# A change to a kernel

A Trainium2 kernel in Tile for eight cores. Each change is traced through the code before it is run; then its result is given, and at the end why.

## The inputs

From the reference program:

~~~python
D_MODEL = 1024
BATCH = 1
SEQ = 512
DEPTH = 1
DA_HEADS = 8
DA_DK = 64
DA_DV = 2 * DA_DK
Q_BLOCK = 128
ML_HEADS = 4
ML_DK = 128
ML_DV = 256
ML_CHUNK = 128
CONV_K = 4
PEER_HEADS = 8
PEER_TOPK = 16
N_KEYS = 128
N_EXPERTS = N_KEYS * N_KEYS
PEER_DKEY = 128
PEER_CHUNK = 128
DA_QK_W = DA_HEADS * 2 * DA_DK
DA_V_W = DA_HEADS * DA_DV
ML_QK_W = ML_HEADS * ML_DK
ML_V_W = ML_HEADS * ML_DV
IN_SIZES = (DA_QK_W, DA_QK_W, DA_V_W, ML_QK_W, ML_QK_W, ML_V_W, ML_V_W,
            ML_HEADS, ML_HEADS, D_MODEL, D_MODEL)
IN_W = sum(IN_SIZES)
ALPHA = (2 * DEPTH) ** 0.25
BETA = (8 * DEPTH) ** -0.25
LN_EPS = 1e-5
kernel_name = "hybrid_diffattn_mlstm_peer_deepnorm_adaln"
~~~

The reference program's inputs, by name, type and shape, before any split over the cores:

~~~text
x: bfloat16 [1, 512, 1024]
c: bfloat16 [1, 1024]
w_ada: bfloat16 [1, 1024, 6144]
b_ada: bfloat16 [1, 6144]
w_in: bfloat16 [1, 1024, 8200]
b_if: bfloat16 [1, 2, 4]
conv_w: bfloat16 [1, 4, 1024]
conv_b: bfloat16 [1, 1024]
da_lambda: bfloat16 [1, 4, 64]
da_subln_g: bfloat16 [1, 128]
ml_norm_g: bfloat16 [1, 1024]
w_br_attn: bfloat16 [1, 1024, 1024]
w_br_mlstm: bfloat16 [1, 1024, 1024]
w_out: bfloat16 [1, 1024, 1024]
ln1_g: bfloat16 [1, 1024]
ln1_b: bfloat16 [1, 1024]
peer_wq: bfloat16 [1, 1024, 1024]
peer_keys: bfloat16 [1, 2, 128, 64]
peer_u: bfloat16 [1, 16384, 1024]
peer_v: bfloat16 [1, 16384, 1024]
ln2_g: bfloat16 [1, 1024]
ln2_b: bfloat16 [1, 1024]
~~~

## The kernel

This version passes the check below. Parts that the changes do not touch are left out, as marked.

~~~python
import math
import numpy as np
import ml_dtypes
import concourse.bass as bass
from concourse import mybir
F32 = mybir.dt.float32
BF = mybir.dt.bfloat16
U32 = mybir.dt.uint32
A = mybir.ActivationFunctionType
O = mybir.AluOpType
X = mybir.AxisListType.X
DBG = None
T = 512
D = 1024
G8 = [list(range(8))]
AX = ("core_a", "core_b", "hbm")
ALPHA = 2.0 ** 0.25
EPS = 1e-5
NEG = -1.0e30
OFF = dict(daq=0, dak=1024, dav=2048, mlq=3072, mlk=3584, mlv=4096, mlo=5120,
           mli=6144, mlf=6148, ga=6152, gm=7176)
def input_shard_spec():
    return {
        "peer_u": (None, AX, None),
        "peer_v": (None, AX, None),
    }
def _consts():
    i = np.arange(128)
    eye = np.eye(128, dtype=np.float32)
# ... lines 30 to 39 left out
CAND = [(0, 16), (1, 8), (2, 5), (3, 4), (4, 3), (5, 2), (6, 2), (7, 2)] + [(j, 1) for j in range(8, 16)]
def kernel(tc, ins, outs):
    nc = tc.nc
    V, S, P, PE = nc.vector, nc.scalar, nc.gpsimd, nc.tensor
    out = outs[0]
    def dump(name, ap):
        if DBG is None:
            return
        t = nc.dram_tensor("dbg_" + name, list(ap.shape), ap.dtype)
        nc.sync.dma_start(t[tuple(slice(None) for _ in ap.shape)], ap)
        DBG["dbg_" + name] = 1
# ... lines 51 to 54 left out
    pid = nc.sync.partition_id()
    head = pid // 2
    other = pid + 1 - (pid % 2) * 2
    mm_i = [0]
    SYNC = mybir.DependencyInfo(mybir.DependencyClass.Sync, mybir.DependencyReason.DATA)
    bulk = []
    def load(dst, src, lag=4):
        d = nc.sync.dma_start(out=dst, in_=src)
        if len(bulk) >= lag:
            tc.add_manual_dep(d.ins, bulk[-lag].ins.name, SYNC, reason="bound the queue")
        bulk.append(d)
    def evac(dst, src):
        mm_i[0] += 1
        if mm_i[0] % 2:
            S.copy(dst, src)
        else:
            V.tensor_copy(dst, src)
    def gather(dst, src, pat="R p f -> S p R f"):
        with tc.collective(replica_groups=G8, shared_outs=[dst], sems=1) as cc:
            (recv,) = cc.sems
            inc = cc.remote_dma_broadcast_einops(dst, src, remote_sem=recv, repeat=pat)
            cc.wait_inc(recv, inc, acquire=[dst])
    def a2a(dst, src, pat="R P S F -> S P R F"):
        with tc.collective(replica_groups=G8, shared_outs=[dst], sems=1) as cc:
            (recv,) = cc.sems
            inc = cc.remote_dma_broadcast_einops(dst, src, remote_sem=recv, rearrange=pat)
            cc.wait_inc(recv, inc, acquire=[dst])
    with (
        tc.sbuf_pool(name="keep", bufs=1) as kp,
        tc.sbuf_pool(name="w16p", bufs=4) as w16p,
        tc.psum_pool(name="psm", bufs=4) as psm,
        tc.psum_pool(name="pst", bufs=2) as pst,
        tc.psum_pool(name="pss", bufs=2) as pss,
        tc.tile_pool(name="drm", bufs=1, space=bass.MemoryType.DRAM) as drm,
    ):
        def mm_t(bf=False):
            return psm.tile([128, 1024], BF, name="mm") if bf else psm.tile([128, 512], F32, name="mm")
        def tr_t():
            return pst.tile([128, 1024], BF, name="tr")
        def sm_t():
            return pss.tile([128, 512], F32, name="sm")
        cb = kp.tile([128, 384], BF, name="cb")
        cf = kp.tile([128, 384], F32, name="cf")
        cint = kp.tile([128, 178], U32, name="cint")
        cvec = kp.tile([128, 8], BF, name="cvec")
        onesb = kp.tile([1, 512], BF, name="onesb")
        negb = kp.tile([1, 128], BF, name="negb")
        onesf = kp.tile([128, 128], F32, name="onesf")
        mhalf = kp.tile([128, 8], F32, name="mhalf")
# ... lines 104 to 108 left out
        V.memset(mhalf[:], -0.5)
        ident, maskN, maskT = (cb[:, i * 128:(i + 1) * 128] for i in range(3))
        identf, triu, pairf = (cf[:, i * 128:(i + 1) * 128] for i in range(3))
        iota7 = cint[:, 0:128]
        code50 = cint[:, 128:178]
        def rsqrt(dst, src):
            P.tensor_tensor(dst, src, mhalf[0:src.shape[0], 0:src.shape[1]], op=O.pow)
        with tc.sbuf_pool(name="ph1", bufs=1) as p1, tc.sbuf_pool(name="ph1b", bufs=2) as p1b:
            wada_src = ins["w_ada"][0].rearrange("(p k) n -> p k n", p=128)
            wada1 = p1.tile([128, 8, 256], BF, name="wada1")
            nc.sync.dma_start(out=wada1[:], in_=wada_src[:, :, bass.ds(pid * 256, 256)])
            bada = p1.tile([6, 128], BF, name="bada")
            nc.sync.dma_start(out=bada[0:2, :], in_=ins["b_ada"][0, bass.ds(pid * 256, 256)].rearrange("(j p) -> j p", p=128))
            nc.sync.dma_start(out=bada[2:6, :], in_=ins["b_ada"][0, bass.ds(pid * 512 + 2048, 512)].rearrange("(j p) -> j p", p=128))
            xs = p1.tile([128, 4, D], BF, name="xs")
            for tb in range(4):
                nc.sync.dma_start(out=xs[:, tb], in_=ins["x"][0, tb * 128:(tb + 1) * 128, :])
            nc.scalar.dma_start(out=cf[:], in_=cf_d[:, :])
            win = ins["w_in"][0].rearrange("(k p) n -> p k n", p=128)
            wn = p1.tile([128, 8, 386], BF, name="wn")
            load(wn[:, :, 0:128], win[:, :, bass.ds(pid * 128 + OFF["mlv"], 128)])
            load(wn[:, :, 128:256], win[:, :, bass.ds(other * 128 + OFF["mlv"], 128)])
            load(wn[:, :, 256:384], win[:, :, bass.ds(pid * 128 + OFF["dav"], 128)])
            with nc.allow_non_contiguous_dma(reason="gate columns"):
                load(wn[:, :, 384:385], win[:, :, bass.ds(head + OFF["mli"], 1)])
                load(wn[:, :, 385:386], win[:, :, bass.ds(head + OFF["mlf"], 1)])
            wt = {}
            def load_w(nm, idx):
                wt[nm] = p1.tile([128, 8, 128], BF, name="w_" + nm)
                load(wt[nm][:], win[:, :, bass.ds(idx * 128 + OFF[nm], 128)])
            load_w("daq", pid)
            load_w("dak", pid)
            cwr = p1.tile([4, 256], BF, name="cwr")
            load(cwr[:, 0:128], ins["conv_w"][0, :, bass.ds(head * 128, 128)])
            load(cwr[:, 128:256], ins["conv_w"][0, :, bass.ds(head * 128 + 512, 128)])
            cbr = p1.tile([1, 256], BF, name="cbr")
            load(cbr[:, 0:128], ins["conv_b"][:, bass.ds(head * 128, 128)])
            load(cbr[:, 128:256], ins["conv_b"][:, bass.ds(head * 128 + 512, 128)])
            bif = p1.tile([128, 2], BF, name="bif")
            load(bif[:, 0:1], ins["b_if"][0, 0:1, bass.ds(head, 1)].partition_broadcast(128))
            load(bif[:, 1:2], ins["b_if"][0, 1:2, bass.ds(head, 1)].partition_broadcast(128))
            lamt = p1.tile([128, 256], BF, name="lamt")
            load(lamt[:], ins["da_lambda"][0].rearrange("a b -> (a b)").partition_broadcast(128))
            grow = p1.tile([2, 128], BF, name="grow")
# ... lines 153 to 159 left out
            cf32 = p1.tile([128, 8], F32, name="cf32")
            th = p1.tile([128, 8], F32, name="cth")
# ... lines 162 to 165 left out
            shl = p1.tile([128, 8, 2], BF, name="shl")
            V.tensor_copy(shl[:, :, 0], th[:])
            V.tensor_sub(shl[:, :, 1], th[:], shl[:, :, 0])
            def ada(w, nj, j0, nm):
                modp = sm_t()
                for j in range(nj):
                    for k in range(8):
                        PE.matmul(modp[:, 2 * j:2 * j + 2], lhsT=w[:, k, j * 128:(j + 1) * 128], rhs=shl[:, k, :],
                                  start=(k == 0), stop=(k == 7))
                PE.matmul(modp[:, 16:16 + nj], lhsT=bada[:], rhs=ident[0:6, j0:j0 + nj], start=True, stop=True)
                modc = p1.tile([128, nj], F32, name=nm + "c")
                mv = modp[:, 0:2 * nj].rearrange("p (j h) -> p j h", h=2)
                V.reduce_sum(modc[:], mv, axis=X)
                V.tensor_add(modc[:], modc[:], modp[:, 16:16 + nj])
                modall = kp.tile([128, 8, nj], F32, name=nm)
                gather(modall[:], modc[:])
                return modall[:].rearrange("p r j -> p (r j)")
            mod1 = ada(wada1, 2, 0, "mod1")
            sc1p = kp.tile([128, 8], F32, name="sc1p")
            V.tensor_scalar_add(sc1p[:], mod1[:, 8:16], 1.0)
            xh = xs
            for tb in range(4):
                st = p1b.tile([128, 2, 6], F32, name="st")
                for hh in range(2):
                    V.bn_stats(st[:, hh, :], xs[:, tb, hh * 512:(hh + 1) * 512])
                ag = p1b.tile([128, 2], F32, name="ag")
                V.bn_aggr(ag[:], st[:].rearrange("p a b -> p (a b)"))
                rs = p1b.tile([128, 1], F32, name="rs")
# ... lines 194 to 196 left out
            hT = p1.tile([128, 8, T], BF, name="hT")
# ... lines 198 to 205 left out
            for k in range(8):
# ... lines 207 to 209 left out
                else:
                    V.tensor_scalar(hT[:, k, :], src, sc1p[:, k:k + 1], mod1[:, k:k + 1], op0=O.mult, op1=O.add)
            wada2 = p1.tile([128, 8, 512], BF, name="xs")
            for hh in range(2):
                load(wada2[:, hh * 4:(hh + 1) * 4], wada_src[:, hh * 4:(hh + 1) * 4, bass.ds(pid * 512 + 2048, 512)])
            cw_ps = sm_t()
            PE.matmul(cw_ps[:, 0:4], lhsT=cwr[:, 0:128], rhs=ident[0:4, 0:4], start=True, stop=True)
            PE.matmul(cw_ps[:, 4:8], lhsT=cwr[:, 128:256], rhs=ident[0:4, 0:4], start=True, stop=True)
            PE.matmul(cw_ps[:, 8:10], lhsT=grow[:], rhs=ident[0:2, 0:2], start=True, stop=True)
            cwc = p1.tile([128, 10], F32, name="cwc")
            V.tensor_copy(cwc[:], cw_ps[:, 0:10])
            gml = p1.tile([128, 2], F32, name="gml")
            V.tensor_scalar_mul(gml[:, 0:1], cwc[:, 8:9], 0.5)
            V.tensor_scalar_mul(gml[:, 1:2], cwc[:, 9:10], 0.8)
            dg = p1.tile([128, 8, 128], BF, name="dg")
            for j in range(8):
                V.tensor_scalar_mul(dg[:, j, :], ident, cwc[:, j:j + 1])
            biff = p1.tile([128, 2], F32, name="biff")
            V.tensor_copy(biff[:], bif[:])
            lp = p1.tile([128, 2], F32, name="lp")
            ljunk = p1.tile([128, 2, 64], F32, name="ljunk")
# ... lines 231 to 233 left out
            nlam = p1.tile([128, 1], F32, name="nlam")
            lpe = p1.tile([128, 2], F32, name="lpe")
            S.activation(lpe[:], lp[:], A.Exp)
            V.scalar_tensor_tensor(nlam[:], lpe[:, 1:2], -0.2, lpe[:, 0:1], op0=O.add, op1=O.subtract)
            def zT(nm):
                ps = mm_t()
                for k in range(8):
                    PE.matmul(ps[:], lhsT=wt[nm][:, k, :], rhs=hT[:, k, :], start=(k == 0), stop=(k == 7))
                return ps
            vml = p1.tile([128, 4, 257], BF, name="vml")
            vda = p1.tile([128, 4, 128], BF, name="vda")
            gif = p1.tile([128, 2, 4], F32, name="gif")
            V.memset(vml[:, :, 256:257], 1.0)
            for tb in range(4):
                ps = mm_t()
                for k in range(8):
                    PE.matmul(ps[:, 0:386], lhsT=hT[:, k, tb * 128:(tb + 1) * 128], rhs=wn[:, k, :], start=(k == 0), stop=(k == 7))
                V.tensor_add(gif[:, :, tb], ps[:, 384:386], biff[:])
                S.copy(vml[:, tb, 0:256], ps[:, 0:256])
                V.tensor_copy(vda[:, tb, :], ps[:, 256:384])
            gi, gf = gif[:, 0, :], gif[:, 1, :]
            ab = p1.tile([128, 4], F32, name="ab")
# ... lines 256 to 258 left out
            lf = p1.tile([128, 4], F32, name="lf")
            V.scalar_tensor_tensor(lf[:], gf, 0.0, ab[:], op0=O.min, op1=O.subtract)
            ex = p1.tile([128, 4], F32, name="ex")
# ... lines 262 to 266 left out
            cc_ = p1.tile([128, 4], F32, name="cc_")
            V.tensor_sub(cc_[:], gi, cum[:, 0:4])
            crow = sm_t()
            for tb in range(4):
                PE.matmul(crow[0:1, tb * 128:(tb + 1) * 128], lhsT=cc_[:, tb:tb + 1], rhs=identf, start=True, stop=True)
            crs = p1.tile([1, 512], F32, name="crs")
            S.copy(crs[:], crow[0:1, :])
            Mr = p1.tile([1, 512], F32, name="Mr")
            V.tensor_tensor_scan(Mr[:], crs[:], crs[:], 0.0, op0=O.max, op1=O.max)
            Mhl = p1.tile([1, 2, 512], BF, name="Mhl")
            V.tensor_copy(Mhl[:, 0, :], Mr[:])
            V.tensor_sub(Mhl[:, 1, :], Mr[:], Mhl[:, 0, :])
            bsb = p1.tile([128, 4], F32, name="bsb")
            V.tensor_sub(bsb[:], gi, cc_[:])
            qT = p1.tile([128, 512], BF, name="qT")
            kT = p1.tile([128, 512], BF, name="kT")
# ... lines 283 to 286 left out
            yaT = p1.tile([128, 8, 64], BF, name="yaT")
            ymT = p1.tile([128, 8, 64], BF, name="ymT")
            ssq = p1.tile([128, 8], F32, name="ssq")
            s0s = p1.tile([128, 4], F32, name="s0s")
            oda = sm_t()
            for qb in range(4):
                n = 128 * (qb + 1)
                pr, sm1 = [], None
                for m in range(2):
# ... lines 296 to 298 left out
                    mx = p1b.tile([128, 1], F32, name=f"mx{m}")
                    V.tensor_reduce(mx[:], sc[:, 0:n], axis=X, op=O.max, negate=True)
                    p = p1b.tile([128, 512], F32, name=f"p{m}")
                    if m == 0:
                        acc = s0s[:, qb:qb + 1]
                    else:
                        sm1 = p1b.tile([128, 1], F32, name="sm1")
# ... lines 306 to 310 left out
                a = p1b.tile([128, 512], BF, name="a")
# ... lines 312 to 315 left out
                aT = p1b.tile([128, 512], BF, name="aT")
# ... lines 317 to 319 left out
                junk = p1b.tile([128, 256], BF, name="junk")
                S.activation(junk[:, 0:128], oda[:, qb * 128:(qb + 1) * 128], A.Square, accum_out=ssq[:, qb:qb + 1])
            qkT = {}
            for nm, ci in [("mlq", 0), ("mlk", 1)]:
                ps = zT(nm)
                pre = p1.tile([128, 515], BF, name="pre_" + nm)
                V.memset(pre[:, 0:3], 0.0)
# ... lines 327 to 331 left out
                tq = p1b.tile([128, 512], F32, name="E")
                S.activation(tq[:], cv[:], A.Tanh, scale=0.5)
                qkT[nm] = p1.tile([128, 512], BF, name="T_" + nm)
# ... lines 335 to 344 left out
            emt = p1.tile([128, 4], F32, name="emt")
            V.tensor_add(emt[:], bsb[:], cum[:, 8:12])
            S.activation(emt[:], emt[:], A.Exp, scale=-1.0)
            PT = p1.tile([128, 4, 512], BF, name="PT")
            for j in range(4):
                E = p1b.tile([128, 512], F32, name="E")
# ... lines 351 to 357 left out
            sa = p1.tile([128, 4], F32, name="sa")
# ... lines 359 to 363 left out
            for qb in range(4):
                yb = p1b.tile([128, 128], BF, name="yb")
                V.tensor_scalar_mul(yb[:], oda[:, qb * 128:(qb + 1) * 128], sa[:, qb:qb + 1])
                PE.transpose(tp[:, qb * 128:(qb + 1) * 128], yb[:], ident)
            V.tensor_scalar_mul(yaT[:].rearrange("p s t -> p (s t)"), tp[:, 0:512], gml[:, 1:2])
            yaall = kp.tile([128, 8, 64], BF, name="yaall")
            a2a(yaall[:], yaT[:])
            ps = zT("mlo")
            to = p1.tile([128, 512], BF, name="to")
            S.activation(to[:], ps[:], A.Tanh, scale=0.5)
            sgo = p1.tile([128, 512], BF, name="sgo")
            V.tensor_scalar(sgo[:], to[:], 1.0, gml[:, 0:1], op0=O.add, op1=O.mult)
            gates = p1.tile([128, 8, 2, 64], BF, name="gates")
            for i, nm in enumerate(["ga", "gm"]):
                ps = zT(nm)
                S.activation(gates[:, :, i, :], ps[:].rearrange("p (s t) -> p s t", s=8), A.Tanh, scale=0.5)
            nums = []
            nq = p1.tile([128, 4], F32, name="nq")
            for tb in range(4):
                nu = mm_t()
                for j in range(tb + 1):
                    PE.matmul(nu[:, 0:257], lhsT=PT[:, j, tb * 128:(tb + 1) * 128], rhs=vml[:, j, :], start=(j == 0), stop=(j == tb))
                nums.append(nu)
                junk = p1b.tile([128, 256], BF, name="junk")
# ... lines 388 to 396 left out
            for tb in range(4):
                yb = p1b.tile([128, 128], BF, name="yb")
                V.tensor_scalar_mul(yb[:], nums[tb][:, 0:128], nq[:, tb:tb + 1])
                PE.transpose(tp[:, tb * 128:(tb + 1) * 128], yb[:], ident)
            V.tensor_mul(ymT[:].rearrange("p s t -> p (s t)"), tp[:, 0:512], sgo[:])
            ymall = kp.tile([128, 8, 64], BF, name="ymall")
            a2a(ymall[:], ymT[:])
            gall = kp.tile([128, 8, 2, 64], BF, name="gall")
            a2a(gall[:].rearrange("p r a t -> p r (a t)"), gates[:].rearrange("p s a t -> p s (a t)"))
            mod2 = ada(wada2, 4, 2, "mod2")
            mrow_ps = sm_t()
            PE.matmul(mrow_ps[0:32, 0:128], lhsT=mod2, rhs=identf, start=True, stop=True)
            mrow = p1.tile([32, 128], F32, name="mrow")
            S.copy(mrow[:], mrow_ps[0:32, 0:128])
            mrow_d = drm.tile([32, 128], F32, name="mrow_d")
            nc.sync.dma_start(out=mrow_d[:], in_=mrow[:])
            rows = kp.tile([128, 4, 512], F32, name="rows")
            mrow_f = mrow_d[:].rearrange("(q d) c -> q (d c)", q=4)
            for dh in range(2):
                for q in range(4):
                    nc.sync.dma_start(out=rows[dh * 64:(dh + 1) * 64, q, :],
                                      in_=mrow_f[q, dh * 512:(dh + 1) * 512].partition_broadcast(64))
            wD = {}
            names = ["w_br_attn", "w_br_mlstm", "w_out", "peer_wq"]
            uT = kp.tile([128, 16, 8, 128], BF, name="uT")
            for q4 in range(4):
                for e in range(q4 * 4, q4 * 4 + 4):
                    un = p1.tile([128, D], BF, name="un", bufs=3)
                    load(un[:], ins["peer_u"][0, e * 128:(e + 1) * 128, :])
                    tp = tr_t()
                    for k in range(8):
                        PE.transpose(tp[:, k * 128:(k + 1) * 128], un[:, k * 128:(k + 1) * 128], ident)
                    evac(uT[:, e].rearrange("p k e -> p (k e)"), tp[:])
                nm = names[q4]
                wD[nm] = w16p.tile([128, 8, D], BF, name="w16")
                src = ins[nm][0].rearrange("(k p) n -> p k n", p=128)
                for hh in range(8):
                    load(wD[nm][:, hh:hh + 1], src[:, hh:hh + 1])
        with tc.sbuf_pool(name="ph2", bufs=1, reuse_waits="tile") as p2, tc.sbuf_pool(name="ph2b", bufs=4, reuse_waits="tile") as p2b:
            xres = p2.tile([128, 512], BF, name="xres")
            lnr = p2.tile([128, 4, 512], BF, name="lnr")
            for dh in range(2):
                load(xres[dh * 64:(dh + 1) * 64, :], ins["x"][0, bass.ds(pid * 64, 64), dh * 512:(dh + 1) * 512])
                for i, nm in enumerate(["ln1_g", "ln1_b", "ln2_g", "ln2_b"]):
                    load(lnr[dh * 64:(dh + 1) * 64, i, :], ins[nm][0, dh * 512:(dh + 1) * 512].partition_broadcast(64))
            kn = p2.tile([128, 2, 64], BF, name="kn")
            load(kn[:], ins["peer_keys"][0].rearrange("a n d -> n a d"))
            def proj(w, act):
                ps = mm_t()
                for j in range(8):
                    for r in range(8):
                        PE.matmul(ps[:, j * 64:(j + 1) * 64], lhsT=w[:, r, j * 128:(j + 1) * 128], rhs=act[:, r, :], start=(r == 0), stop=(r == 7))
                return ps
            sc2b = p2.tile([128, 512], F32, name="sc2b")
            gt1h = p2.tile([128, 512], F32, name="gt1h")
# ... lines 452 to 454 left out
            ya_ = p2.tile([128, 8, 64], F32, name="ya_")
            V.scalar_tensor_tensor(ya_[:], gall[:, :, 0, :], 1.0, pa[:].rearrange("p (j t) -> p j t", j=8), op0=O.add, op1=O.mult)
            pm = proj(wD["w_br_mlstm"], ymall)
            ym_ = p2.tile([128, 8, 64], F32, name="ym_")
            V.scalar_tensor_tensor(ym_[:], gall[:, :, 1, :], 1.0, pm[:].rearrange("p (j t) -> p j t", j=8), op0=O.add, op1=O.mult)
            yT = p2.tile([128, 8, 64], BF, name="yT")
            V.tensor_add(yT[:], ya_[:], ym_[:])
            po = mm_t()
            for dh in range(2):
                for k in range(8):
                    PE.matmul(po[dh * 64:(dh + 1) * 64, :], lhsT=yT[:, k, :], rhs=wD["w_out"][:, k, dh * 512:(dh + 1) * 512], start=(k == 0), stop=(k == 7))
            def lnorm(dst, src, nm, g, b):
                st = p2.tile([128, 6], F32, name=nm + "st")
                V.bn_stats(st[:], src)
                ag = p2.tile([128, 2], F32, name=nm + "ag")
                V.bn_aggr(ag[:], st[:])
                V.scalar_tensor_tensor(ag[:, 1:2], ag[:, 0:1], ag[:, 0:1], ag[:, 1:2], op0=O.mult, op1=O.add)
                pp = sm_t()
                PE.matmul(pp[:, 0:2], lhsT=pairf, rhs=ag[:], start=True, stop=True)
                mu = p2.tile([128, 2], F32, name=nm + "mu")
                V.tensor_copy(mu[:], pp[:, 0:2])
                var = p2.tile([128, 1], F32, name=nm + "var")
                V.scalar_tensor_tensor(var[:], mu[:, 0:1], mu[:, 0:1], mu[:, 1:2], op0=O.mult, op1=O.subtract)
                V.tensor_scalar(var[:], var[:], -1.0, EPS, op0=O.mult, op1=O.add)
                rsqrt(var[:], var[:])
                V.scalar_tensor_tensor(src, src, mu[:, 0:1], g, op0=O.subtract, op1=O.mult)
                V.scalar_tensor_tensor(dst, src, var[:], b, op0=O.mult, op1=O.add)
            u1 = p2.tile([128, 512], F32, name="u1")
            V.tensor_mul(u1[:], po[:], gt1h[:])
            V.scalar_tensor_tensor(u1[:], xres[:], ALPHA, u1[:], op0=O.mult, op1=O.add)
            x1 = p2.tile([128, 512], F32, name="x1")
            lnorm(x1[:], u1[:], "l1", lnr[:, 0, :], lnr[:, 1, :])
            h2f = p2.tile([128, 512], F32, name="h2f")
            S.copy(h2f[:], x1[:])
            h2 = p2.tile([128, 512], BF, name="h2")
            lnorm(h2[:], h2f[:], "l2", sc2b[:], rows[:, 1, :])
            tp = tr_t()
            for j in range(4):
                PE.transpose(tp[:, j * 128:(j + 1) * 128], h2[:, j * 128:(j + 1) * 128], ident)
            h2T = p2.tile([128, 4, 2, 64], BF, name="h2T")
            V.tensor_copy(h2T[:].rearrange("p j d t -> p (j d t)"), tp[:, 0:512])
            h2all = p2.tile([128, 8, 512], BF, name="h2all")
            gather(h2all[:], h2T[:].rearrange("p j d t -> p (j d t)"))
            h2v = h2all[:].rearrange("p r (j d t) -> p r j d t", j=4, d=2)
            dump("x1", x1[:])
            dump("h2", h2[:])
            keysT = p2.tile([128, 128], BF, name="keysT")
            tp = tr_t()
            PE.transpose(tp[:, 0:128], kn[:].rearrange("n a d -> n (a d)"), ident)
            V.tensor_copy(keysT[:], tp[:, 0:128])
            irep = p2.tile([128, 128, 16], BF, name="irep")
            P.iota(irep[:], pattern=[[1, 128], [0, 16]], base=0, channel_multiplier=0, allow_small_or_imprecise_dtypes=True)
            j16 = p2b.tile([128, 16, 128], BF, name="t4k")
# ... lines 508 to 513 left out
            qpT = p2.tile([128, 8, 64], BF, name="qpT")
            S.copy(qpT[:].rearrange("p h t -> p (h t)"), pq[:])
            ss = p2.tile([128, 2, 4, 128], U32, name="ss")
            sv = p2.tile([128, 2, 4, 16], F32, name="sv")
# ... lines 518 to 530 left out
            siu = p2.tile([128, 2, 4, 16], U32, name="siu")
            V.tensor_scalar(siu[:], sv[:].bitcast(U32), 127, None, op0=O.bitwise_and)
            sirep = p2b.tile([128, 16, 8, 16], BF, name="t4k")
            S.copy(sirep[:], siu[:].rearrange("p a g j -> p j (a g)").unsqueeze(3).to_broadcast([128, 16, 8, 16]))
            cand = p2.tile([128, 4, 50], F32, name="cand")
# ... lines 536 to 544 left out
            cv = p2.tile([128, 4, 16], F32, name="cv")
# ... lines 546 to 550 left out
            ef = p2.tile([128, 4, 16], F32, name="ef")
            V.tensor_tensor(ef[:], cv[:], cv[:, :, 0:1].to_broadcast([128, 4, 16]), op=O.subtract)
            S.activation(ef[:], ef[:], A.Exp)
            jj = p2.tile([128, 2, 4, 16], U32, name="jj")
            V.tensor_scalar(jj[:, 0], cv[:].bitcast(U32), 255, 4, op0=O.bitwise_and, op1=O.logical_shift_right)
            V.tensor_scalar(jj[:, 1], cv[:].bitcast(U32), 15, None, op0=O.bitwise_and)
            jf = p2.tile([128, 128], BF, name="jf")
            V.tensor_copy(jf[:], jj[:].rearrange("p i g k -> p (i g k)"))
            eq = p2b.tile([128, 16, 128], BF, name="t4k")
# ... lines 560 to 563 left out
            vals = p2.tile([128, 192], BF, name="vals")
            V.tensor_tensor(vals[:, 0:128], eq[:, 0], eq[:, 1], op=O.add)
            es = p2.tile([128, 4], F32, name="es")
            V.reduce_sum(es[:], ef[:], axis=X)
            V.reciprocal(es[:], es[:])
            V.tensor_tensor(vals[:, 128:192].rearrange("p (g k) -> p g k", g=4), ef[:], es[:].unsqueeze(2).to_broadcast([128, 4, 16]), op=O.mult)
            dump("vals", vals[:])
            vsel = p2.tile([128, 3, 64], BF, name="vsel")
            for hh in range(2):
                vps = sm_t()
                for q in range(3):
                    PE.matmul(vps[hh * 64:(hh + 1) * 64, q * 64:(q + 1) * 64],
                              lhsT=vals[hh * 64:(hh + 1) * 64, q * 64:(q + 1) * 64],
                              rhs=ident[hh * 64:(hh + 1) * 64, hh * 64:(hh + 1) * 64], start=True, stop=True)
                V.tensor_copy(vsel[hh * 64:(hh + 1) * 64].rearrange("p q t -> p (q t)"), vps[hh * 64:(hh + 1) * 64, 0:192])
            gsend = [w16p.tile([128, 8, 16, 64], BF, name="w16")[:].rearrange("p s e t -> p (s e t)").rearrange("p (h s e t) -> p h s e t", h=2, s=8, e=16)][0]
            grecv = [w16p.tile([128, 8, 16, 64], BF, name="w16")[:].rearrange("p s e t -> p (s e t)").rearrange("p (h s e t) -> p h s e t", h=2, s=8, e=16)][0]
            for q in range(4):
                oa = p2b.tile([128, 128, 16], BF, name="t4k")
                ob = p2b.tile([128, 128, 16], BF, name="t4k")
                tsl = slice(q * 16, (q + 1) * 16)
                V.tensor_tensor(ob[:], irep[:], vsel[:, 1, tsl].unsqueeze(1).to_broadcast([128, 128, 16]), op=O.is_equal)
                V.tensor_tensor(ob[:], ob[:], vsel[:, 2, tsl].unsqueeze(1).to_broadcast([128, 128, 16]), op=O.mult)
                V.tensor_tensor(oa[:], irep[:], vsel[:, 0, tsl].unsqueeze(1).to_broadcast([128, 128, 16]), op=O.is_equal)
                for t4 in range(4):
# ... lines 589 to 593 left out
                    dst = gsend[:, h].rearrange("p s e t -> p (s e) t")[:, :, tq0:tq0 + 4]
                    S.copy(dst, gp[:].rearrange("p (t i) -> p i t", t=4))
                if q % 2 == 1:
                    h = q // 2
                    a2a(grecv[:, h].rearrange("p r e t -> p r (e t)"), gsend[:, h].rearrange("p s e t -> p s (e t)"))
            actT = w16p.tile([128, 16, 512], BF, name="w16")
            for e in range(16):
                ps = mm_t()
                for kk in range(8):
                    dh, j = kk // 4, kk % 4
                    PE.matmul(ps[:], lhsT=uT[:, e, kk, :], rhs=h2v[:, :, j, dh, :], start=(kk == 0), stop=(kk == 7))
                S.activation(actT[:, e, :], ps[:], A.Gelu)
            vt = p2.tile([128, 16, D], BF, name="vt")
            vsrc = ins["peer_v"][0].rearrange("(e p) d -> p e d", p=128)
            for q in range(16):
                load(vt[:, q:q + 1], vsrc[:, q:q + 1])
            wTt = w16p.tile([128, 16, 512], BF, name="w16")
            for h in range(2):
# ... lines 612 to 616 left out
            NP = 4
            yfb = w16p.tile([128, 2, NP, 8, 2, 64], BF, name="w16")
            yfT = [yfb[:, 0, i] for i in range(NP)]
            yfr = [yfb[:, 1, i] for i in range(NP)]
            for c in range(8):
                ps = mm_t()
                cc8 = (c % 2) * 4 + c // 2
                for e in range(16):
                    PE.matmul(ps[:], lhsT=vt[:, e, cc8 * 128:(cc8 + 1) * 128], rhs=wTt[:, e, :], start=(e == 0), stop=(e == 15))
                evac(yfT[c // 2][:, :, c % 2, :], ps[:].rearrange("p (s t) -> p s t", s=8))
                if c % 2 == 1:
# ... lines 628 to 634 left out
            o1 = p2.tile([128, 512], F32, name="ya_")
            V.tensor_mul(o1[:], yp[:], rows[:, 3, :])
            V.scalar_tensor_tensor(o1[:], x1[:], ALPHA, o1[:], op0=O.mult, op1=O.add)
            ob_ = p2.tile([128, 512], BF, name="ob_")
            lnorm(ob_[:], o1[:], "l3", lnr[:, 2, :], lnr[:, 3, :])
            oall = p2.tile([128, 8, 512], BF, name="h2all")
            gather(oall[:], ob_[:], "R p f -> S p R f")
            for dh in range(2):
                nc.sync.dma_start(out=out[0].rearrange("(r t) d -> t r d", r=8)[:, :, dh * 512:(dh + 1) * 512], in_=oall[dh * 64:(dh + 1) * 64])
~~~

## The check

Each version is built for the chip and then run in the instruction-level simulator with its race detector on. The run must end, and the outputs must be finite and agree with the reference within bounds. A version can fail by a data race, a semaphore race, a deadlock, NaN or inf, wrong values, a read of memory that it has not written, or a refusal by the build. The simulator fills memory that was never written with NaN and refuses most reads of bytes that still belong to an earlier tile. Tile gives a tile its slot at its first write; tiles of one tag take their slots in the order in which the code first writes them, while other ready work may be reordered; a deadlock over slots is found when the kernel is built.

## Change 1, to the kernel above

~~~diff
--- before.py
+++ after.py
@@ -69,16 +69,21 @@
             S.copy(dst, src)
         else:
             V.tensor_copy(dst, src)
+    cur = {}
+    def open_cc(dsts):
+        cur["ctx"] = tc.collective(replica_groups=G8, shared_outs=dsts, sems=len(dsts))
+        cur["cc"] = cur["ctx"].__enter__()
+        cur["sems"] = list(cur["cc"].sems)
+    def close_cc():
+        cur["ctx"].__exit__(None, None, None)
     def gather(dst, src, pat="R p f -> S p R f"):
-        with tc.collective(replica_groups=G8, shared_outs=[dst], sems=1) as cc:
-            (recv,) = cc.sems
-            inc = cc.remote_dma_broadcast_einops(dst, src, remote_sem=recv, repeat=pat)
-            cc.wait_inc(recv, inc, acquire=[dst])
+        cc, recv = cur["cc"], cur["sems"].pop(0)
+        inc = cc.remote_dma_broadcast_einops(dst, src, remote_sem=recv, repeat=pat)
+        cc.wait_inc(recv, inc, acquire=[dst])
     def a2a(dst, src, pat="R P S F -> S P R F"):
-        with tc.collective(replica_groups=G8, shared_outs=[dst], sems=1) as cc:
-            (recv,) = cc.sems
-            inc = cc.remote_dma_broadcast_einops(dst, src, remote_sem=recv, rearrange=pat)
-            cc.wait_inc(recv, inc, acquire=[dst])
+        cc, recv = cur["cc"], cur["sems"].pop(0)
+        inc = cc.remote_dma_broadcast_einops(dst, src, remote_sem=recv, rearrange=pat)
+        cc.wait_inc(recv, inc, acquire=[dst])
     with (
         tc.sbuf_pool(name="keep", bufs=1) as kp,
         tc.sbuf_pool(name="w16p", bufs=4) as w16p,
@@ -111,6 +116,10 @@
         identf, triu, pairf = (cf[:, i * 128:(i + 1) * 128] for i in range(3))
         iota7 = cint[:, 0:128]
         code50 = cint[:, 128:178]
+        xres = kp.tile([128, 512], BF, name="xres")
+        lnr = kp.tile([128, 4, 512], BF, name="lnr")
+        kn = kp.tile([128, 2, 64], BF, name="kn")
+        uT = kp.tile([128, 16, 8, 128], BF, name="uT")
         def rsqrt(dst, src):
             P.tensor_tensor(dst, src, mhalf[0:src.shape[0], 0:src.shape[1]], op=O.pow)
         with tc.sbuf_pool(name="ph1", bufs=1) as p1, tc.sbuf_pool(name="ph1b", bufs=2) as p1b:
@@ -125,13 +134,15 @@
                 nc.sync.dma_start(out=xs[:, tb], in_=ins["x"][0, tb * 128:(tb + 1) * 128, :])
             nc.scalar.dma_start(out=cf[:], in_=cf_d[:, :])
             win = ins["w_in"][0].rearrange("(k p) n -> p k n", p=128)
-            wn = p1.tile([128, 8, 386], BF, name="wn")
+            wn_ = p1.tile([128, 3, D], BF, name="wn")
+            wnb = p1.tile([128, 8, 2], BF, name="wnb")
+            wn = wn_[:].rearrange("p a d -> p (a d)").rearrange("p (k c) -> p k c", k=8)
             load(wn[:, :, 0:128], win[:, :, bass.ds(pid * 128 + OFF["mlv"], 128)])
             load(wn[:, :, 128:256], win[:, :, bass.ds(other * 128 + OFF["mlv"], 128)])
             load(wn[:, :, 256:384], win[:, :, bass.ds(pid * 128 + OFF["dav"], 128)])
             with nc.allow_non_contiguous_dma(reason="gate columns"):
-                load(wn[:, :, 384:385], win[:, :, bass.ds(head + OFF["mli"], 1)])
-                load(wn[:, :, 385:386], win[:, :, bass.ds(head + OFF["mlf"], 1)])
+                load(wnb[:, :, 0:1], win[:, :, bass.ds(head + OFF["mli"], 1)])
+                load(wnb[:, :, 1:2], win[:, :, bass.ds(head + OFF["mlf"], 1)])
             wt = {}
             def load_w(nm, idx):
                 wt[nm] = p1.tile([128, 8, 128], BF, name="w_" + nm)
@@ -166,6 +177,12 @@
             shl = p1.tile([128, 8, 2], BF, name="shl")
             V.tensor_copy(shl[:, :, 0], th[:])
             V.tensor_sub(shl[:, :, 1], th[:], shl[:, :, 0])
+            mods = {nm: kp.tile([128, 8, nj], F32, name=nm) for nm, nj in [("mod1", 2), ("mod2", 4)]}
+            yaall = kp.tile([128, 8, 64], BF, name="yaall")
+            ymall = kp.tile([128, 8, 64], BF, name="ymall")
+            gall = kp.tile([128, 8, 2, 64], BF, name="gall")
+            gall_f = gall[:].rearrange("p r a t -> p r (a t)")
+            open_cc([mods["mod1"][:], mods["mod2"][:], yaall[:], gall_f, ymall[:]])
             def ada(w, nj, j0, nm):
                 modp = sm_t()
                 for j in range(nj):
@@ -177,7 +194,7 @@
                 mv = modp[:, 0:2 * nj].rearrange("p (j h) -> p j h", h=2)
                 V.reduce_sum(modc[:], mv, axis=X)
                 V.tensor_add(modc[:], modc[:], modp[:, 16:16 + nj])
-                modall = kp.tile([128, 8, nj], F32, name=nm)
+                modall = mods[nm]
                 gather(modall[:], modc[:])
                 return modall[:].rearrange("p r j -> p (r j)")
             mod1 = ada(wada1, 2, 0, "mod1")
@@ -212,6 +229,32 @@
             wada2 = p1.tile([128, 8, 512], BF, name="xs")
             for hh in range(2):
                 load(wada2[:, hh * 4:(hh + 1) * 4], wada_src[:, hh * 4:(hh + 1) * 4, bass.ds(pid * 512 + 2048, 512)])
+            wD = {}
+            for nm in ["w_br_attn", "w_br_mlstm", "w_out", "peer_wq"]:
+                wD[nm] = w16p.tile([128, 8, D], BF, name="w16")
+                src = ins[nm][0].rearrange("(k p) n -> p k n", p=128)
+                for hh in range(8):
+                    load(wD[nm][:, hh:hh + 1], src[:, hh:hh + 1])
+                if nm == "w_br_mlstm":
+                    for dh in range(2):
+                        load(xres[dh * 64:(dh + 1) * 64, :], ins["x"][0, bass.ds(pid * 64, 64), dh * 512:(dh + 1) * 512])
+                        for i, nm2 in enumerate(["ln1_g", "ln1_b", "ln2_g", "ln2_b"]):
+                            load(lnr[dh * 64:(dh + 1) * 64, i, :], ins[nm2][0, dh * 512:(dh + 1) * 512].partition_broadcast(64))
+                    load(kn[:], ins["peer_keys"][0].rearrange("a n d -> n a d"))
+            uns = []
+            for q in range(5):
+                n = (4, 3, 4, 3, 2)[q]
+                un = p1.tile([128, 4, D], BF, name="xs") if q % 2 == 0 else p1.tile([128, 3, D], BF, name="wn")
+                e0 = (0, 4, 7, 11, 14)[q]
+                for e in range(n):
+                    load(un[:, e], ins["peer_u"][0, (e0 + e) * 128:(e0 + e + 1) * 128, :])
+                    uns.append(un[:, e])
+            def u_transposes():
+                for e in range(16):
+                    tp = tr_t()
+                    for k in range(8):
+                        PE.transpose(tp[:, k * 128:(k + 1) * 128], uns[e][:, k * 128:(k + 1) * 128], ident)
+                    evac(uT[:, e].rearrange("p k e -> p (k e)"), tp[:])
             cw_ps = sm_t()
             PE.matmul(cw_ps[:, 0:4], lhsT=cwr[:, 0:128], rhs=ident[0:4, 0:4], start=True, stop=True)
             PE.matmul(cw_ps[:, 4:8], lhsT=cwr[:, 128:256], rhs=ident[0:4, 0:4], start=True, stop=True)
@@ -247,7 +290,9 @@
             for tb in range(4):
                 ps = mm_t()
                 for k in range(8):
-                    PE.matmul(ps[:, 0:386], lhsT=hT[:, k, tb * 128:(tb + 1) * 128], rhs=wn[:, k, :], start=(k == 0), stop=(k == 7))
+                    PE.matmul(ps[:, 0:384], lhsT=hT[:, k, tb * 128:(tb + 1) * 128], rhs=wn[:, k, :], start=(k == 0), stop=(k == 7))
+                for k in range(8):
+                    PE.matmul(ps[:, 384:386], lhsT=hT[:, k, tb * 128:(tb + 1) * 128], rhs=wnb[:, k, :], start=(k == 0), stop=(k == 7))
                 V.tensor_add(gif[:, :, tb], ps[:, 384:386], biff[:])
                 S.copy(vml[:, tb, 0:256], ps[:, 0:256])
                 V.tensor_copy(vda[:, tb, :], ps[:, 256:384])
@@ -269,7 +314,8 @@
             crow = sm_t()
             for tb in range(4):
                 PE.matmul(crow[0:1, tb * 128:(tb + 1) * 128], lhsT=cc_[:, tb:tb + 1], rhs=identf, start=True, stop=True)
-            crs = p1.tile([1, 512], F32, name="crs")
+            crs_ = p1b.tile([128, 512], F32, name="p1")
+            crs = crs_[0:1]
             S.copy(crs[:], crow[0:1, :])
             Mr = p1.tile([1, 512], F32, name="Mr")
             V.tensor_tensor_scan(Mr[:], crs[:], crs[:], 0.0, op0=O.max, op1=O.max)
@@ -319,6 +365,19 @@
                     PE.matmul(oda[:, qb * 128:(qb + 1) * 128], lhsT=aT[:, kb * 128:(kb + 1) * 128], rhs=vda[:, kb, :], start=(kb == 0), stop=(kb == qb))
                 junk = p1b.tile([128, 256], BF, name="junk")
                 S.activation(junk[:, 0:128], oda[:, qb * 128:(qb + 1) * 128], A.Square, accum_out=ssq[:, qb:qb + 1])
+            mod2 = ada(wada2, 4, 2, "mod2")
+            mrow_ps = sm_t()
+            PE.matmul(mrow_ps[0:32, 0:128], lhsT=mod2, rhs=identf, start=True, stop=True)
+            mrow = p1.tile([32, 128], F32, name="mrow")
+            S.copy(mrow[:], mrow_ps[0:32, 0:128])
+            mrow_d = drm.tile([32, 128], F32, name="mrow_d")
+            nc.sync.dma_start(out=mrow_d[:], in_=mrow[:])
+            rows = kp.tile([128, 4, 512], F32, name="rows")
+            mrow_f = mrow_d[:].rearrange("(q d) c -> q (d c)", q=4)
+            for dh in range(2):
+                for q in range(4):
+                    nc.sync.dma_start(out=rows[dh * 64:(dh + 1) * 64, q, :],
+                                      in_=mrow_f[q, dh * 512:(dh + 1) * 512].partition_broadcast(64))
             qkT = {}
             for nm, ci in [("mlq", 0), ("mlk", 1)]:
                 ps = zT(nm)
@@ -366,7 +425,6 @@
                 V.tensor_scalar_mul(yb[:], oda[:, qb * 128:(qb + 1) * 128], sa[:, qb:qb + 1])
                 PE.transpose(tp[:, qb * 128:(qb + 1) * 128], yb[:], ident)
             V.tensor_scalar_mul(yaT[:].rearrange("p s t -> p (s t)"), tp[:, 0:512], gml[:, 1:2])
-            yaall = kp.tile([128, 8, 64], BF, name="yaall")
             a2a(yaall[:], yaT[:])
             ps = zT("mlo")
             to = p1.tile([128, 512], BF, name="to")
@@ -377,6 +435,7 @@
             for i, nm in enumerate(["ga", "gm"]):
                 ps = zT(nm)
                 S.activation(gates[:, :, i, :], ps[:].rearrange("p (s t) -> p s t", s=8), A.Tanh, scale=0.5)
+            a2a(gall_f, gates[:].rearrange("p s a t -> p s (a t)"))
             nums = []
             nq = p1.tile([128, 4], F32, name="nq")
             for tb in range(4):
@@ -399,48 +458,9 @@
                 V.tensor_scalar_mul(yb[:], nums[tb][:, 0:128], nq[:, tb:tb + 1])
                 PE.transpose(tp[:, tb * 128:(tb + 1) * 128], yb[:], ident)
             V.tensor_mul(ymT[:].rearrange("p s t -> p (s t)"), tp[:, 0:512], sgo[:])
-            ymall = kp.tile([128, 8, 64], BF, name="ymall")
             a2a(ymall[:], ymT[:])
-            gall = kp.tile([128, 8, 2, 64], BF, name="gall")
-            a2a(gall[:].rearrange("p r a t -> p r (a t)"), gates[:].rearrange("p s a t -> p s (a t)"))
-            mod2 = ada(wada2, 4, 2, "mod2")
-            mrow_ps = sm_t()
-            PE.matmul(mrow_ps[0:32, 0:128], lhsT=mod2, rhs=identf, start=True, stop=True)
-            mrow = p1.tile([32, 128], F32, name="mrow")
-            S.copy(mrow[:], mrow_ps[0:32, 0:128])
-            mrow_d = drm.tile([32, 128], F32, name="mrow_d")
-            nc.sync.dma_start(out=mrow_d[:], in_=mrow[:])
-            rows = kp.tile([128, 4, 512], F32, name="rows")
-            mrow_f = mrow_d[:].rearrange("(q d) c -> q (d c)", q=4)
-            for dh in range(2):
-                for q in range(4):
-                    nc.sync.dma_start(out=rows[dh * 64:(dh + 1) * 64, q, :],
-                                      in_=mrow_f[q, dh * 512:(dh + 1) * 512].partition_broadcast(64))
-            wD = {}
-            names = ["w_br_attn", "w_br_mlstm", "w_out", "peer_wq"]
-            uT = kp.tile([128, 16, 8, 128], BF, name="uT")
-            for q4 in range(4):
-                for e in range(q4 * 4, q4 * 4 + 4):
-                    un = p1.tile([128, D], BF, name="un", bufs=3)
-                    load(un[:], ins["peer_u"][0, e * 128:(e + 1) * 128, :])
-                    tp = tr_t()
-                    for k in range(8):
-                        PE.transpose(tp[:, k * 128:(k + 1) * 128], un[:, k * 128:(k + 1) * 128], ident)
-                    evac(uT[:, e].rearrange("p k e -> p (k e)"), tp[:])
-                nm = names[q4]
-                wD[nm] = w16p.tile([128, 8, D], BF, name="w16")
-                src = ins[nm][0].rearrange("(k p) n -> p k n", p=128)
-                for hh in range(8):
-                    load(wD[nm][:, hh:hh + 1], src[:, hh:hh + 1])
+            close_cc()
         with tc.sbuf_pool(name="ph2", bufs=1, reuse_waits="tile") as p2, tc.sbuf_pool(name="ph2b", bufs=4, reuse_waits="tile") as p2b:
-            xres = p2.tile([128, 512], BF, name="xres")
-            lnr = p2.tile([128, 4, 512], BF, name="lnr")
-            for dh in range(2):
-                load(xres[dh * 64:(dh + 1) * 64, :], ins["x"][0, bass.ds(pid * 64, 64), dh * 512:(dh + 1) * 512])
-                for i, nm in enumerate(["ln1_g", "ln1_b", "ln2_g", "ln2_b"]):
-                    load(lnr[dh * 64:(dh + 1) * 64, i, :], ins[nm][0, dh * 512:(dh + 1) * 512].partition_broadcast(64))
-            kn = p2.tile([128, 2, 64], BF, name="kn")
-            load(kn[:], ins["peer_keys"][0].rearrange("a n d -> n a d"))
             def proj(w, act):
                 ps = mm_t()
                 for j in range(8):
@@ -463,6 +483,7 @@
             for dh in range(2):
                 for k in range(8):
                     PE.matmul(po[dh * 64:(dh + 1) * 64, :], lhsT=yT[:, k, :], rhs=wD["w_out"][:, k, dh * 512:(dh + 1) * 512], start=(k == 0), stop=(k == 7))
+            scr = p2.tile([128, 512], F32, name="scr")
             def lnorm(dst, src, nm, g, b):
                 st = p2.tile([128, 6], F32, name=nm + "st")
                 V.bn_stats(st[:], src)
@@ -477,23 +498,24 @@
                 V.scalar_tensor_tensor(var[:], mu[:, 0:1], mu[:, 0:1], mu[:, 1:2], op0=O.mult, op1=O.subtract)
                 V.tensor_scalar(var[:], var[:], -1.0, EPS, op0=O.mult, op1=O.add)
                 rsqrt(var[:], var[:])
-                V.scalar_tensor_tensor(src, src, mu[:, 0:1], g, op0=O.subtract, op1=O.mult)
-                V.scalar_tensor_tensor(dst, src, var[:], b, op0=O.mult, op1=O.add)
+                V.scalar_tensor_tensor(scr[:], src, mu[:, 0:1], g, op0=O.subtract, op1=O.mult)
+                V.scalar_tensor_tensor(dst, scr[:], var[:], b, op0=O.mult, op1=O.add)
             u1 = p2.tile([128, 512], F32, name="u1")
             V.tensor_mul(u1[:], po[:], gt1h[:])
             V.scalar_tensor_tensor(u1[:], xres[:], ALPHA, u1[:], op0=O.mult, op1=O.add)
             x1 = p2.tile([128, 512], F32, name="x1")
             lnorm(x1[:], u1[:], "l1", lnr[:, 0, :], lnr[:, 1, :])
-            h2f = p2.tile([128, 512], F32, name="h2f")
-            S.copy(h2f[:], x1[:])
             h2 = p2.tile([128, 512], BF, name="h2")
-            lnorm(h2[:], h2f[:], "l2", sc2b[:], rows[:, 1, :])
+            lnorm(h2[:], x1[:], "l2", sc2b[:], rows[:, 1, :])
             tp = tr_t()
             for j in range(4):
                 PE.transpose(tp[:, j * 128:(j + 1) * 128], h2[:, j * 128:(j + 1) * 128], ident)
             h2T = p2.tile([128, 4, 2, 64], BF, name="h2T")
             V.tensor_copy(h2T[:].rearrange("p j d t -> p (j d t)"), tp[:, 0:512])
             h2all = p2.tile([128, 8, 512], BF, name="h2all")
+            gsend = [w16p.tile([128, 8, 16, 64], BF, name="w16")[:].rearrange("p s e t -> p (s e t)").rearrange("p (h s e t) -> p h s e t", h=2, s=8, e=16)][0]
+            grecv = [w16p.tile([128, 8, 16, 64], BF, name="w16")[:].rearrange("p s e t -> p (s e t)").rearrange("p (h s e t) -> p h s e t", h=2, s=8, e=16)][0]
+            open_cc([h2all[:]] + [grecv[:, h].rearrange("p r e t -> p r (e t)") for h in range(2)])
             gather(h2all[:], h2T[:].rearrange("p j d t -> p (j d t)"))
             h2v = h2all[:].rearrange("p r (j d t) -> p r j d t", j=4, d=2)
             dump("x1", x1[:])
@@ -569,16 +591,17 @@
             V.tensor_tensor(vals[:, 128:192].rearrange("p (g k) -> p g k", g=4), ef[:], es[:].unsqueeze(2).to_broadcast([128, 4, 16]), op=O.mult)
             dump("vals", vals[:])
             vsel = p2.tile([128, 3, 64], BF, name="vsel")
-            for hh in range(2):
-                vps = sm_t()
-                for q in range(3):
-                    PE.matmul(vps[hh * 64:(hh + 1) * 64, q * 64:(q + 1) * 64],
-                              lhsT=vals[hh * 64:(hh + 1) * 64, q * 64:(q + 1) * 64],
-                              rhs=ident[hh * 64:(hh + 1) * 64, hh * 64:(hh + 1) * 64], start=True, stop=True)
-                V.tensor_copy(vsel[hh * 64:(hh + 1) * 64].rearrange("p q t -> p (q t)"), vps[hh * 64:(hh + 1) * 64, 0:192])
-            gsend = [w16p.tile([128, 8, 16, 64], BF, name="w16")[:].rearrange("p s e t -> p (s e t)").rearrange("p (h s e t) -> p h s e t", h=2, s=8, e=16)][0]
-            grecv = [w16p.tile([128, 8, 16, 64], BF, name="w16")[:].rearrange("p s e t -> p (s e t)").rearrange("p (h s e t) -> p h s e t", h=2, s=8, e=16)][0]
-            for q in range(4):
+            def sel():
+                for hh in range(2):
+                    vps = sm_t()
+                    for q in range(3):
+                        PE.matmul(vps[hh * 64:(hh + 1) * 64, q * 64:(q + 1) * 64],
+                                  lhsT=vals[hh * 64:(hh + 1) * 64, q * 64:(q + 1) * 64],
+                                  rhs=ident[hh * 64:(hh + 1) * 64, hh * 64:(hh + 1) * 64], start=True, stop=True)
+                    V.tensor_copy(vsel[hh * 64:(hh + 1) * 64].rearrange("p q t -> p (q t)"), vps[hh * 64:(hh + 1) * 64, 0:192])
+            u_transposes()
+            actT = w16p.tile([128, 16, 512], BF, name="w16")
+            def g_chunk(q):
                 oa = p2b.tile([128, 128, 16], BF, name="t4k")
                 ob = p2b.tile([128, 128, 16], BF, name="t4k")
                 tsl = slice(q * 16, (q + 1) * 16)
@@ -596,13 +619,22 @@
                 if q % 2 == 1:
                     h = q // 2
                     a2a(grecv[:, h].rearrange("p r e t -> p r (e t)"), gsend[:, h].rearrange("p s e t -> p s (e t)"))
-            actT = w16p.tile([128, 16, 512], BF, name="w16")
-            for e in range(16):
+            def act_block(e):
                 ps = mm_t()
                 for kk in range(8):
                     dh, j = kk // 4, kk % 4
                     PE.matmul(ps[:], lhsT=uT[:, e, kk, :], rhs=h2v[:, :, j, dh, :], start=(kk == 0), stop=(kk == 7))
                 S.activation(actT[:, e, :], ps[:], A.Gelu)
+            with tc.manual_schedule(engines={mybir.EngineType.PE}):
+                for e in range(9):
+                    act_block(e)
+                sel()
+                for q in range(4):
+                    act_block(9 + q)
+                    g_chunk(q)
+                for e in range(13, 16):
+                    act_block(e)
+            close_cc()
             vt = p2.tile([128, 16, D], BF, name="vt")
             vsrc = ins["peer_v"][0].rearrange("(e p) d -> p e d", p=128)
             for q in range(16):
@@ -618,6 +650,8 @@
             yfb = w16p.tile([128, 2, NP, 8, 2, 64], BF, name="w16")
             yfT = [yfb[:, 0, i] for i in range(NP)]
             yfr = [yfb[:, 1, i] for i in range(NP)]
+            oall = p2.tile([128, 8, 512], BF, name="h2all")
+            open_cc([yfr[i].rearrange("p r a t -> p r (a t)") for i in range(NP)] + [oall[:]])
             for c in range(8):
                 ps = mm_t()
                 cc8 = (c % 2) * 4 + c // 2
@@ -637,7 +671,7 @@
             V.scalar_tensor_tensor(o1[:], x1[:], ALPHA, o1[:], op0=O.mult, op1=O.add)
             ob_ = p2.tile([128, 512], BF, name="ob_")
             lnorm(ob_[:], o1[:], "l3", lnr[:, 2, :], lnr[:, 3, :])
-            oall = p2.tile([128, 8, 512], BF, name="h2all")
             gather(oall[:], ob_[:], "R p f -> S p R f")
+            close_cc()
             for dh in range(2):
                 nc.sync.dma_start(out=out[0].rearrange("(r t) d -> t r d", r=8)[:, :, dh * 512:(dh + 1) * 512], in_=oall[dh * 64:(dh + 1) * 64])
~~~

### Trace

1. The hunks, in order.
 - Helpers: `open_cc`/`close_cc` replace one collective per transfer; each transfer pops one semaphore from `cur["sems"]`.
 - `kp` now takes `xres`, `lnr`, `kn`, and `uT` earlier.
 - `wn` becomes a [128, 3, D] tile viewed as [128, 8, 384], plus `wnb` [128, 8, 2].
 - The first `open_cc` names five destinations; `ada` uses `mods`.
 - Loads of `wD`, `xres`, `lnr`, `kn` and five `un` tiles under tags "xs" and "wn" (one slot each) move early; `u_transposes` is only defined there.
 - The projection is split into columns 0:384 and 384:386 of one bank.
 - `crs` becomes row 0 of a `p1b` tile, tag "p1".
 - The `mod2`/`mrow`/`rows` block moves ahead of the mlq/mlk loop.
 - The `gall` transfer precedes `ymall`; `close_cc` stands at the end of ph1.
 - ph2 loses its loads of `xres`, `lnr` and `kn`; `scr` replaces the in-place writes of `lnorm` and `h2f`.
 - `gsend`, `grecv` and the second `open_cc` move before the h2 gather.
 - `vsel` becomes `sel()`; `u_transposes()` is called in ph2; `actT`, `g_chunk` and `act_block` run under a PE manual schedule.
 - A third `open_cc` covers `yfr` and `oall`.

2. Semaphore counts. The first context has `sems=len(dsts)` = 5; the calls are mod1, mod2, yaall, `gall_f`, ymall, which is 5 pops. The second has `[h2all[:]]` plus two `grecv` halves, 3 semaphores; the calls are one gather plus `a2a` at q=1 and q=3, 3 pops. The third has 4 + 1; the printed gather of `oall` is one, and the `yfr` transfers lie in left-out lines 628 to 634. Within one context each transfer pops its own semaphore, so no two transfers of a context meet on one wait.

3. Split projection. `wn_` holds 3*1024 = 3072 elements, and 8*384 = 3072. The k=0 matmul into `ps[:, 384:386]` carries the start flag and so clears written bits across the bank. The Trainium skill (PSUM) says bits and not data are cleared. By then the 0:384 group has run k=7, so nothing accumulates onto it again. Correct.

4. `crs`. `p1` is [128, 512] F32 in the `qb` loop with m=1, the same shape as `crs_`. Its readers, the scan on `crs[:]`, come before that loop. Two slots exist, and the write is `S.copy(crs[:], crow[0:1, :])`. This closes.

5. `lnorm`. `scr` is written by the first `scalar_tensor_tensor` and read by the next. The call with `x1[:]` as source no longer changes it, so the later `x1[:], ALPHA` read still sees x1. `bn_stats` reads `src` before any write of it. Correct.

6. Space in bytes per partition. ph1: `kp` gains 1024 + 4096 + 256 = 5376; `p1` loses three `un` slots (6144) and `crs` (2048), and `wn` goes from 6176 to 6144 + 32. Net is about -2816. In ph2 the 5376 moves from `p2` to `kp`, and `scr` (2048) replaces `h2f` (2048). No growth.

7. Tag "w16", four slots. First come the four `wD` tiles. After them `grecv`, `actT` and `gsend` take slots, with `grecv` perhaps placed when the context opens. Their predecessors are read by the projections before `u_transposes`. `wTt` is the fourth and `yfb` follows on a released slot. No cycle is seen among these alone.

8. PSUM tag "sm", two slots. `oda` is live across the moved mod2 block. `modp` takes a slot once `cum`, still read for `emt`, or `oda` is released, and neither waits for `modp`; it is read by `reduce_sum` and `tensor_add`, and is released; `mrow_ps` then takes a slot. `mod2` at this place needs only `wada2`, `shl` and `bada`, all written earlier. Closed.

9. Tags "xs" and "wn", one slot each. Writes to "xs" in code order: `xs`, `wada2`, un 0, un 2, un 4. To "wn": `wn_`, un 1, un 3. The block numbers are 0-3, 4-6, 7-10, 11-13, 14-15, sixteen in all.
 - un 0 waits for `wada2`, whose readers are in `ada(wada2, 4, 2, "mod2")`, still in ph1. That is satisfiable.
 - un 1 waits for the readers of `wn_`, the tb loop. Also satisfiable.
 - un 2 waits for un 0's release. Its only readers are `PE.transpose(tp[...], uns[e][...], ident)` for e=0..3, inside `u_transposes`.

10. Where is `u_transposes()` called? The only call follows `def sel()` and sits inside `with ... ph2`. The ph1 pools have already ended at `close_cc()` and the dedent. Thus un 2, un 3 and un 4 cannot be loaded until PE work traced in ph2 has run, while the tiles belong to `p1`. Suspicion: can that PE work run while the ph1 region is still held?

11. What must run before the transposes? Each `tp = tr_t()` takes tag "tr", two slots. Tiles of that tag are first written in code order. In ph2 the order is: h2's `tp`, the `tp` for `keysT`, then the sixteen of `u_transposes`. So block e=0 cannot be placed before h2's `tp` has been written. That write transposes `h2[...]`, which needs `lnorm` l2, `x1`, `u1`, `po`, `yT`, `ya_` and `ym_`. It also needs `scr` and `h2`. All are tiles of `p2`.

12. What must run before those p2 tiles? `ph2` opens after `ph1` closes and takes over its space; `reuse_waits="tile"` makes a p2 tile wait for the releases of earlier tiles in the bytes it takes. The p1 slots "xs" (8192 bytes) and "wn" (6144 bytes) are released only after blocks 14-15 (un 4) and 11-13 (un 3) are transposed. Is any early p2 tile on those bytes? Ahead of "xs" in `p1` come `wada1`, 8*256*2 = 4096, and `bada`, 256. In order of creation "xs" therefore covers about 4352 to 12544. In `p2`, `sc2b` and `gt1h` fill 0 to 4096, then `ya_` 4096 to 6144 and `ym_` 6144 to 8192, followed by `yT`, `scr`, `u1` and more. `ya_` and `ym_` fall on "xs" under that layout. The exact layout is the builder's, but the p2 tiles needed for h2 amount to some 16 KiB near the base, and "xs" and "wn" are early entries of `p1`.

13. The cycle, then: the first write of `ya_` waits for un 4's release; un 4's release waits for transposes of blocks 14-15; those wait, by tag order, for h2's `tp`; h2 waits for `ya_`. Reordering other ready work does not break it, since no link is an engine-order choice. Even the first step, transposing un 0 early so that un 2 may load, is held by the "tr" order.

14. Could the pool instead free `un` at the end of ph1? Then `ya_` would overwrite un 0 before `u_transposes` reads it, and the read would meet another tile's bytes. The releases depend on all accessors of a tile, the transposes included, so the wait is the likelier form.

15. Remaining places. `actT` and `gsend` under the manual PE order: `act_block(9+q)` before `g_chunk(q)`, with `vsel` written by `sel()` before `g_chunk(0)`. `oall` under "h2all" waits for the `act_block(15)` readers, which precede the third `open_cc`. Nothing further is found.

16. Weighing: the strongest fault is that `un` tiles of a closed one-slot pool are read only in the next phase, behind tiles which need the same space. It is met while slots are allotted, so a deadlock is forecast at build. A read of overwritten bytes, or a refusal over the closed pool, are the lesser possibilities.

Verdict before the run: it deadlocks (chance of passing: 12 in 100).

### Result

The version deadlocked.

~~~text
concourse.bass_interp.DeadlockException: Deadlock detected!
Tile xs_366 (needed by I-367, InstDMACopy from kernel.py::62) is waiting for a slot of tag 'xs' (without tag= or offset=, a tile's tag is its name) of pool 'ph1' (bufs=1); all of that tag's slots are held by xs_357.
If the tiles on a line above must be live at the same time, raise bufs= for their tag or give some of them another tag.
Core 0, ins I-372, InstDMACopy from kernel.py::62 deadlocked waiting for instruction I-367, InstDMACopy from kernel.py::62 to complete in instruction I-372
Core 0, ins I-373, InstDMACopy from kernel.py::62 deadlocked waiting for instruction I-368, InstDMACopy from kernel.py::62 to complete in instruction I-373
Core 0, ins I-904, BassTilePoolBoundary (release boundary of pool ph1) from kernel.py::125 deadlocked waiting for instruction I-1325, InstMatmult from kernel.py::256 to complete in instruction I-904
Core 0, ins I-904, BassTilePoolBoundary (release boundary of pool ph1) from kernel.py::125 deadlocked waiting for instruction I-1300, InstMatmult from kernel.py::256 to complete in instruction I-904
Core 0, ins I-904, BassTilePoolBoundary (release boundary of pool ph1) from kernels/tile_
~~~

## Trying a fix

Steps 9 and 10 found it: xs_366 is un 2, I-367 its first load, and xs_357 is un 0, read only by the ph2 call. I-372 and I-373 are un 3's loads under lag 4. The call belongs in ph1, after the ymall transfer.

~~~diff
--- before.py
+++ after.py
@@ -460,4 +460,5 @@
             V.tensor_mul(ymT[:].rearrange("p s t -> p (s t)"), tp[:, 0:512], sgo[:])
             a2a(ymall[:], ymT[:])
+            u_transposes()
             close_cc()
         with tc.sbuf_pool(name="ph2", bufs=1, reuse_waits="tile") as p2, tc.sbuf_pool(name="ph2b", bufs=4, reuse_waits="tile") as p2b:
@@ -600,5 +601,4 @@
                                   rhs=ident[hh * 64:(hh + 1) * 64, hh * 64:(hh + 1) * 64], start=True, stop=True)
                     V.tensor_copy(vsel[hh * 64:(hh + 1) * 64].rearrange("p q t -> p (q t)"), vps[hh * 64:(hh + 1) * 64, 0:192])
-            u_transposes()
             actT = w16p.tile([128, 16, 512], BF, name="w16")
             def g_chunk(q):
~~~

The transposes of un 0 now need only its load and a tr slot, both obtainable in ph1; its release admits un 2, then un 4, and un 1 admits un 3. The boundary of ph1 no longer waits on ph2. No tile is added, so no space total changes. The remaining risk is a fault hidden behind this one, in the longer collective contexts, the w16 order or the manual PE schedule. Chance of passing: 77 in 100.

The patched version passed the check.

The run confirms that moving the call into ph1 closes the fault; the patched version was not run on a chip. The patch cures it and keeps the early loads of the `wD` tiles, `xres`, `lnr`, `kn`, un 0 and un 1; un 2 to un 4 wait for the transposes of the earlier tile on their tag, which now stand after the ymall transfer. The freedom to place the transposes around the h2 gather is given up. After the `gall_f` transfer would likely serve too. The forecast's "need only its load and a tr slot" is false: the transposes also read `ident`, and un 0's load waits for `wada2`'s release.

## Why change 1 failed

Tile's release of a tile depends on all its accessors, so a pool's boundary waits for a reader traced after it, and the next tile of a one-slot tag waits for that reader as well. `kernel.py::256`, the line of the matmuls that the boundary waits for, is the `PE.transpose` in `u_transposes`. Those transposes come behind h2's `tp` in the order of tag "tr", h2 needs ph2 tiles, and some of these very likely wait for bytes of ph1. Before the change each `un` tile, from a tag with `bufs=3`, was transposed directly after its load and inside ph1, so its slot came free before any ph2 tile was needed.

On a chip. The build stops while the instructions are being ordered, so no program exists and nothing reaches a chip.

The trace in hindsight. The forecast of a deadlock was right; step 10 decided it, by seeing that the readers stand past the end of ph1. The result settles step 14's doubt: the pool waits for the late readers rather than freeing the tiles.

Step 8 is false where it says that `mod2` "needs only `wada2`, `shl` and `bada`": the bias matmul in `ada` also reads `ident`, which is ready by then. Step 11 is false in one point: "All are tiles of `p2`" does not hold for `po`, which `mm_t()` takes from the PSUM pool `psm`; the others it names are p2 tiles, so the chain stands.

Recounted: blocks 4+3+4+3+2 = 16, semaphores 5 and 3, `kp` gain 5376 bytes, ph1 net -2816. Step 12's byte layout was a guess, and the message as printed names no ph2 tile, so which one closes the cycle remains likely only. Step 2 left the `yfr` transfers to unprinted lines. The patched version passed with the five `un` tiles still on their two one-slot tags, so the sharing of the slots was not a fault by itself: it took the late readers as well.

To carry over. When loads move into an earlier pool phase, check, for every tile whose slot or bytes are used again, that its readers do not need, directly or through the order of another tag, anything that waits for that slot or those bytes. A reader traced after the pool ends holds both until it has run, whatever `bufs` is.
